# A change to a kernel

A Trainium2 kernel in raw Bass. Each change is traced through the code before it is run; then its result is given, and at the end why.

## The inputs

From the reference program:

~~~python
D_MODEL = 1024
BATCH = 1
SEQ = 1024
DEPTH = 2
DEC_BATCH = 8
DEC_SEQ = 4
PAST_LEN = 256
PAGE_SIZE = 128
N_MIXERS = 2
N_CONV_LAYERS = (DEPTH + 1) // 2
N_ATTN_LAYERS = DEPTH // 2
N_HEADS = 16
HEAD_DIM = D_MODEL // N_HEADS
CONV_WIDTH = 3
D_FF = 2816
Q_BLOCK = 128
NORM_EPS = 1e-6
SB_BIAS_MEAN = -6.0
kernel_name = "hybrid_shortconv_stickbreaking_convffn_step"
_drawn_inputs = setup_inputs
def setup_inputs(seed: int = 0) -> dict:
    key = jax.random.key(seed)
    ks = jax.random.split(key, 24)
    n_pages = PAST_LEN // PAGE_SIZE
    n_used = DEC_BATCH * n_pages
    n_pool = (5 * n_used + 3) // 4
    nrm = jax.random.normal
    f32 = jnp.float32
    d, w = D_MODEL, CONV_WIDTH
    perm = jax.random.permutation(ks[0], n_pool)[:n_used]
    page_table = perm.reshape(DEC_BATCH, n_pages).astype(jnp.int32)
    return {
        "x_prompt": nrm(ks[1], (BATCH, SEQ, d), f32),
        "x_sample": nrm(ks[2], (DEC_BATCH, DEC_SEQ, d), f32),
        "cache_k": nrm(ks[3], (N_ATTN_LAYERS, n_pool, PAGE_SIZE, N_HEADS, HEAD_DIM), f32),
        "cache_v": nrm(ks[4], (N_ATTN_LAYERS, n_pool, PAGE_SIZE, N_HEADS, HEAD_DIM), f32),
        "state_conv": nrm(ks[5], (N_CONV_LAYERS, DEC_BATCH, w - 1, d), f32),
        "state_ffn": nrm(ks[6], (DEPTH, DEC_BATCH, w - 1, D_FF), f32),
        "page_table": page_table,
        "norm_mix": 1.0 + 0.02 * nrm(ks[7], (DEPTH, d), f32),
        "norm_ffn": 1.0 + 0.02 * nrm(ks[8], (DEPTH, d), f32),
        "norm_final": 1.0 + 0.02 * nrm(ks[9], (d,), f32),
        "w_sc_in": nrm(ks[10], (N_CONV_LAYERS, d, 3 * d), f32) * d ** -0.5,
        "w_sc_dw": nrm(ks[11], (N_CONV_LAYERS, w, d), f32) * w ** -0.5,
        "w_sc_out": nrm(ks[12], (N_CONV_LAYERS, d, d), f32) * d ** -0.5,
        "w_qkv": nrm(ks[13], (N_ATTN_LAYERS, d, 3 * d), f32) * d ** -0.5,
        "w_o": nrm(ks[14], (N_ATTN_LAYERS, d, d), f32) * d ** -0.5,
        "sb_bias": SB_BIAS_MEAN + 0.5 * nrm(ks[19], (N_ATTN_LAYERS, N_HEADS), f32),
        "w_ffn_up": nrm(ks[15], (DEPTH, d, 2 * D_FF), f32) * d ** -0.5,
        "w_ffn_dw": nrm(ks[16], (DEPTH, w, D_FF), f32) * w ** -0.5,
        "b_ffn_dw": 0.01 * nrm(ks[17], (DEPTH, D_FF), f32),
        "w_ffn_down": nrm(ks[18], (DEPTH, D_FF, d), f32) * D_FF ** -0.5,
    }
def setup_inputs(seed=0):
    import zlib
    import numpy as np
    out = dict(_drawn_inputs(seed))
    spreads = {}
    factors = {'norm_final': 8.123,
     'sb_bias': 29.728,
     'b_ffn_dw': 8.0,
     'cache_k': 8.0,
     'cache_v': 8.0,
     'w_o': 8.0}
    for name, (base, spread) in spreads.items():
        noise = np.random.default_rng([zlib.crc32(name.encode()), seed]).standard_normal(out[name].shape)
        drawn = base * np.exp(spread * noise) if base else spread * noise
        out[name] = __import__('jax').numpy.asarray(drawn.astype(out[name].dtype))
    for name, factor in factors.items():
        out[name] = (out[name] * factor).astype(out[name].dtype)
    return out
~~~

## The kernel

This version passes the check below. Parts that the changes do not touch are left out, as marked.

~~~python
import concourse.bass as bass
from concourse import mybir
from contextlib import ExitStack
P = 128
D = 1024
KC = D // P
SEQ = 1024
NB, NT = 8, 4
NS = NB * NT
T = SEQ + NS
TJ = 3
TW = T // TJ
# ... lines 13 to 24 left out
T_QKV = T_FFN0 + N_FFN
# ... lines 26 to 28 left out
RAW, SPLIT = 2, 3
UNROLL = RAW * SPLIT
# ... lines 31 to 33 left out
TRIP_FILLS = 4 + KC
FULL = {}
FREE = {}
def _count():
    full, free = [0, 0], [0, 0]
    def phase(name, full0, full1, free0=None, free1=None):
        FULL[name] = tuple(full)
        FREE[name] = tuple(free)
        full[0] += full0
        full[1] += full1
        free[0] += full0 if free0 is None else free0
        free[1] += full1 if free1 is None else free1
# ... lines 46 to 48 left out
    phase("wo", KC // 2 - 1, KC // 2, KC // 2, KC // 2)
    phase("ffn1", (FFN_OUT - KC) // 2, (FFN_OUT - KC) // 2)
    phase("end", 0, 0)
_count()
M_SC, M_FFN = 0, (KC, KC + FC)
BLOCKS = TJ * KC
# ... lines 55 to 61 stand in the diff
B_SC_IN, B_SC_OUT, B_FFN0, B_WO, B_FFN1 = 0, TJ, 2 * TJ, 2 * TJ + BLOCKS, 3 * TJ + BLOCKS
TAKEN_FFN0, TAKEN_FFN1 = 0, BLOCKS
RING, QUAD_BANK, MEAN_BANK = 6, 6, 7
# ... lines 65 to 80 stand in the diff
WIDTH = [P * (i + 1) for i in TILE]
WIDE = [i >= 4 for i in TILE]
N_WIDE = sum(WIDE)
CHUNKS = 3 * TJ
PER_HEAD = 2 * STEPS
PER_TURN = 2 * (STEPS + N_WIDE)
PER_SECOND = 2 * N_WIDE
PER_VALUES = STEPS + N_WIDE
# ... lines 89 to 94 stand in the diff
    return 2 * (s + sum(WIDE[:s])) + 2 * u + h + 1
def values_done(s, u):
    if s < 0:
        return values_done(s + STEPS, u) - PER_VALUES
    return s + 1 + sum(WIDE[:s + u])
def second_done(s):
    return 2 * sum(WIDE[:s + 1])
def pair_count(pair, more=None):
    if more is None:
# ... lines 104 to 107 left out
def build(nc, x_in, weights, taps_sc, taps_ffn, state_sc, state_ffn, gains, bias_heads, bias_rows,
# ... lines 109 to 114 left out
    with ctx:
# ... lines 116 to 118 left out
        ctx.enter_context(nc.sbuf_tensor("arena", [P, arena // 4], f32))
# ... lines 120 to 134 left out
        h_hi = sb("h_hi", [P, KC, T], f32r)
        h_lo = sb("h_lo", [P, KC, T], f32r)
# ... lines 137 to 158 left out
        rstd = sb("rstd", [P, T])
# ... lines 160 to 166 left out
        total = sb("total", [P, T])
# ... lines 168 to 172 left out
        a_hi = sb("a_hi", [P, 2, 2, T], f32r)
        a_lo = sb("a_lo", [P, 2, 2, T], f32r)
# ... lines 175 to 202 left out
        bank = [ctx.enter_context(nc.psum_tensor(f"bank{n}", [P, 3 if n < 2 else 2, 512], f32)) for n in range(3)]
        out = [bank[0], bank[1]]
        spare = bank[2]
        def result(s):
            return out[s][:, :, 0:TW]
        score = [out[1][:, 0:2, :].rearrange("p a b -> p (a b)"), spare[:, :, :].rearrange("p a b -> p (a b)")]
        def wide(t):
            return t.rearrange("p (a b) -> p a b", a=TJ)
        def projected(n):
            return bank[n // 3][:, n % 3, 0:TW]
        def tokens(j):
# ... lines 214 to 219 stand in the diff
        def page_v(n, g):
            c = 4 * (n % 2) + 2 * g
            return pages_at[n // 2][:, c:c + 2, 512:1024]
        def square_of(nth, c):
            n = c % SQUARE_RING
            return (square + (c_gate if nth else y))[n // TJ][:, tokens(n % TJ)]
        def sem(name):
            return ctx.enter_context(nc.semaphore(name))
        raw_loaded = [sem(f"raw_loaded{n}") for n in range(RAW)]
        w_high = sem("w_high")
        w_split = sem("w_split")
# ... lines 231 to 236 left out
        taken = [sem("taken0"), sem("taken1")]
# ... lines 238 to 249 left out
        quads = sem("quads")
        quad_copied = sem("quad_copied")
        block_full = sem("block_full")
# ... lines 253 to 261 left out
        lin_taken = sem("lin_taken")
# ... lines 263 to 269 left out
        rstd_made = sem("rstd_made")
# ... lines 271 to 273 left out
        squared = sem("squared")
        summed = sem("summed")
# ... lines 276 to 282 left out
        a_ready = sem("a_ready")
# ... lines 284 to 290 left out
        turn_done = sem("turn_done")
        first_copied = sem("first_copied")
# ... lines 293 to 311 left out
        block = ctx.enter_context(nc.Block())
# ... lines 313 to 427 left out
        def _(pe):
            def three(o, w, c0, hi, lo, first, last, counts=False):
                mm = nc.tensor.matmul(o, w_hi[w][:, c0:c0 + P], hi, start=first, stop=False)
                if counts:
                    mm.then_inc(w_used, 1)
                nc.tensor.matmul(o, w_hi[w][:, c0:c0 + P], lo, start=False, stop=False)
                return nc.tensor.matmul(o, w_lo[w][:, c0:c0 + P], hi, start=False, stop=last)
            def mean_of(nth, j, n):
                pe.wait_ge(summed, summed_by(nth, j))
                nc.tensor.matmul(projected(n), mean[:, :], total[:, tokens(j)], start=True, stop=True).then_inc(mean_full, 1)
# ... lines 438 to 440 left out
            def last_mean(nth):
                pe.wait_ge(root_made, TJ * nth + 1)
                mean_of(nth, 2, 6)
            def linear(tile, ring, s, fill, midway=None):
                pe.wait_ge(w_split, tile + (RAW + 1))
                pe.wait_ge(taken[s], fill + 1)
                for k in range(KC):
                    for j in range(TJ):
                        mm = three(out[s][:, j, 0:TW], ring, k * P, h_hi[:, k, tokens(j)],
                                   h_lo[:, k, tokens(j)], k == 0, k == KC - 1, k == j == 0)
                    if midway is not None:
                        midway(k)
                mm.then_inc(full[s], 1)
            def first_linear(tile, s, fill, h_base):
                pe.wait_ge(w_split, tile + (RAW + 1))
                pe.wait_ge(taken[s], fill + 1)
                for j in range(TJ):
                    for k in range(KC):
                        pe.wait_ge(h_ready, h_base + j * KC + k + 1)
                        mm = three(out[s][:, j, 0:TW], tile % SPLIT, k * P, h_hi[:, k, tokens(j)],
                                   h_lo[:, k, tokens(j)], k == 0, k == KC - 1, k == j == 0)
                mm.then_inc(full[s], 1)
            def opening_tile():
                pe.wait_ge(taken[1], FREE["sc_in"][1] + 1)
                for j in range(TJ):
                    for k in range(KC + 1):
                        o = out[1][:, j, 0:TW]
                        if k < KC:
# ... lines 469 to 471 left out
                            mm = nc.tensor.matmul(o, w_hi[0][:, k * P:k * P + P], h_hi[:, k, tokens(j)], start=k == 0, stop=False)
                            if j == k == 0:
                                mm.then_inc(w_used, 1)
                        if k:
                            c0 = (k - 1) * P
                            pe.wait_ge(h_ready, j * KC + k)
                            nc.tensor.matmul(o, w_hi[0][:, c0:c0 + P], h_lo[:, k - 1, tokens(j)], start=False, stop=False)
                            if j == 0 and k == 1:
                                pe.wait_ge(first_half, 1)
                            if j == 0 and k == KC // 2 + 1:
                                pe.wait_ge(w_split, RAW + 1)
                            mm = nc.tensor.matmul(o, w_lo[0][:, c0:c0 + P], h_hi[:, k - 1, tokens(j)], start=False, stop=k == KC)
                mm.then_inc(full[1], 1)
            def second_tile():
                pe.wait_ge(second_high, 1)
                pe.wait_ge(taken[0], FREE["sc_in"][0] + 1)
                for j in range(TJ):
                    mm = nc.tensor.matmul(out[0][:, j, 0:TW], w_hi[1][:, 0:P], h_hi[:, 0, tokens(j)], start=True, stop=False)
                    if j == 0:
                        mm.then_inc(w_used, 1)
                    nc.tensor.matmul(out[0][:, j, 0:TW], w_hi[1][:, 0:P], h_lo[:, 0, tokens(j)], start=False, stop=False)
                pe.wait_ge(second_low, 1)
                for j in range(TJ):
                    nc.tensor.matmul(out[0][:, j, 0:TW], w_lo[1][:, 0:P], h_hi[:, 0, tokens(j)], start=False, stop=False)
                for k in range(1, KC):
# ... lines 497 to 504 stand in the diff
                pe.wait_ge(taken[s], fill + 1)
                for j in range(TJ):
                    for k in range(KC):
                        mm = three(out[s][:, j, 0:TW], tile % SPLIT, k * P, h_hi[:, k, tokens(j)],
                                   h_lo[:, k, tokens(j)], k == 0, k == KC - 1, k == j == 0)
                    mm.then_inc(block_full, 1)
            def tiles_of(name, tile0, h_base):
                for k in range(KC):
                    s = (k + 1) % 2
                    fill = FREE[name][s] + k // 2
                    if k == 0:
                        first_linear(tile0, s, fill, h_base)
                    elif k == KC - 1:
                        last_linear(tile0 + k, s, fill)
                    else:
                        linear(tile0 + k, (tile0 + k) % SPLIT, s, fill)
            def up(tile, ring0, k0, name, trip, h_base=None, norm=None):
                for n in range(4):
                    s = (k0 + n + 1) % 2
                    fill = trip * TRIP_FILLS + (FREE[name][s] + (k0 + n) // 2)
                    if n == 0 and h_base is not None:
                        first_linear(tile, s, fill, h_base)
                        means(norm)
                    else:
                        linear(tile + n, (ring0 + n) % SPLIT, s, fill,
                               (lambda k: k == 2 and last_mean(norm)) if n == 1 and norm is not None else None)
            def down(tile, ring0, k0, name, trip, slot, group, early_release):
                order = [(f, kk) for f in range(KC) for kk in range(2)]
# ... lines 533 to 535 left out
                for f, kk in order:
                    s = (k0 + f + 1) % 2
                    if f == 0:
                        pe.wait_ge(w_split, tile + (RAW + 1 + kk))
                        pe.wait_ge(a_ready, group * 2 + (3 + kk))
                    if kk == 0:
                        pe.wait_ge(taken[s], trip * TRIP_FILLS + (FREE[name][s] + (k0 + f) // 2 + 1))
                    for j in range(TJ):
                        mm = three(out[s][:, j, 0:TW], (ring0 + kk) % SPLIT, f * P,
                                   a_hi[:, slot, kk, j * TW:(j + 1) * TW],
                                   a_lo[:, slot, kk, j * TW:(j + 1) * TW], kk == 0, kk == 1,
                                   j == 0 and (f, kk) in (order[0], release))
# ... lines 548 to 582 stand in the diff
                name = f"ffn{layer}"
                t0 = (T_FFN0, T_FFN1)[layer]
                g0 = layer * PAIRS
                up(t0, t0, 0, name, 0, (H_FFN0, H_FFN1)[layer], (1, 3)[layer])
                for i in range(FFN_TRIPS):
# ... lines 588 to 596 left out
            for n in range(WARM):
                nc.tensor.matmul(projected(MEAN_BANK)[:, 0:P], mean[:, :], mean[:, :], start=True, stop=True)
            pe.wait_ge(made, 3)
            def sc_in(trip):
                for n in range(6):
                    s = (n + 1) % 2
                    tile, fill = trip * 6 + n, trip * 3 + (FREE["sc_in"][s] + n // 2)
                    if tile == 0:
                        opening_tile()
                    elif tile == 1:
                        second_tile()
# ... lines 608 to 614 stand in the diff
            ffn(0)
            def scores(count, s, par):
                i, width = TILE[s], WIDTH[s]
                pe.wait_ge(keep_done, count(PER_HEAD, 2 * s + 2))
                for n0 in range(0, width, 512):
                    n1 = min(n0 + 512, width)
# ... lines 621 to 627 left out
            def project(count, n, bank_n, chunks=range(KC), h_base=None):
                w, j = n // TJ, n % TJ
                ring = (T_QKV + w) % SPLIT
                for k in chunks:
                    if k == 0 and j == 0:
# ... lines 633 to 640 stand in the diff
                for h in range(2):
                    if u == 0:
                        pe.wait_ge(weighed, count(PER_HEAD, 2 * s + h + 2))
                    if u == 1:
                        pe.wait_ge(first_copied, count(PER_HEAD, 2 * s + h + 1 + FIRST_0))
                    elif s == 0:
                        pe.wait_ge(v_ready, count(2, 2))
                    elif WIDE[s - 1]:
                        pe.wait_ge(second_copied, count(PER_SECOND, second_done(s - 1) - 1 + h))
# ... lines 650 to 656 stand in the diff
                pe.wait_ge(lin_taken, count(CHUNKS, CHUNKS))
                pe.wait_ge(first_copied, count(PER_HEAD, FIRST_0))
                for b in range(QT):
                    mm = nc.tensor.transpose(turned[b // 4][:, b % 4 * P:(b % 4 + 1) * P],
                                             v_t[:, b * P:(b + 1) * P], ident[:, :])
                mm.then_inc(v_turned, 1)
            def values(count, s, u, new_values=False):
                i = TILE[s]
                if u == 0:
                    pe.wait_ge(first_copied, count(PER_HEAD, 2 * s + 2 + FIRST_0))
# ... lines 667 to 675 left out
                for b in blocks(s, u):
                    for h in range(2):
                        cols = slice(DH * h, DH * h + DH)
                        mm = nc.tensor.matmul(attended[cols, i % 4 * P:(i % 4 + 1) * P], v_rows[:, b, cols],
                                              w[h][:, b - 4 * u, :], start=b == 0, stop=b == i)
                mm.then_inc(pv_done, 1)
            def attend(count, after, par):
                for s in range(STEPS):
                    if s + 1 < STEPS:
                        scores(count, s + 1, par)
                    else:
                        pe.wait_ge(lin_taken, after(CHUNKS, 2 * TJ))
                        scores(after, 0, 1 - par)
                    if s == 0:
                        turn_v(count)
                    elif WIDE[s - 1]:
                        values(count, s - 1, 1)
                    ahead = {0: 6, STEPS - 1: KC}.get(s, 0)
                    if ahead:
                        pe.wait_ge(lin_taken, after(CHUNKS, s))
# ... lines 696 to 703 stand in the diff
                        project(after, s, 0, range(ahead, KC))
                    values(count, s, 0)
                    if WIDE[s]:
                        turn(count, s, 1)
            first = pair_count(0)
            for n in range(CHUNKS):
                if n < RING:
                    pe.wait_ge(block_taken, TAKEN_FFN0 + BLOCKS - RING + n + 1)
                else:
                    pe.wait_ge(lin_taken, n - TJ + 1)
# ... lines 714 to 720 stand in the diff
                    pe.wait_ge(lin_taken, 2 * TJ)
                    scores(first, 0, 0)
            for pair in range(KC - 1):
                attend(pair_count(pair), pair_count(pair + 1), pair % 2)
            def turn_new():
                pe.wait_ge(v_copied, KC)
                pe.wait_ge(att_out, 2 * (KC - 1) + OUT_0)
                for c in range(KC):
                    to = (sample_bank, attended)[c // 4]
                    mm = nc.tensor.transpose(to[0:NS, c % 4 * P:(c % 4 + 1) * P], v_s[:, c, :], ident[:, :])
                mm.then_inc(s_vturned, 1)
# ... lines 732 to 760 left out
            def sample_values(bp):
# ... lines 762 to 768 left out
                for page in range(PAGES):
                    for r in range(0, P, 32):
                        b, g = r // 64, r // 32 % 2
                        mm = nc.tensor.matmul(sample_bank[r:r + 32, :], w_ts[:, page, r:r + 32],
                                              page_v(2 * (bp % 2) + b, page)[:, g, :], start=False,
                                              stop=page == PAGES - 1, skip_group_check=True)
                mm.then_inc(s_full, 1)
            def sample_out(bp):
                pe.wait_ge(s_o_rows, bp + 1)
                for cc in range(KC // 2):
                    mm = nc.tensor.transpose(sample_bank[:, cc * P:(cc + 1) * P], o_rows[:, cc * P:(cc + 1) * P], ident[:, :])
                mm.then_inc(s_o_turned, 1)
# ... lines 781 to 806 left out
            sum_four(4, QUADS - 1)
            fold_mean(4, 2)
        @block.scalar
        def _(act):
            def act_op(o, i, func=ACT.Copy, **kw):
                return nc.scalar.activation(o, i, func, **kw)
# ... lines 813 to 816 left out
            def high(nth, f, j):
                act_op(h_hi[:, f, tokens(j)], x[:, f, tokens(j)], scale=gain[:, nth, f:f + 1]).then_inc(h_high, 1)
            def square_block(nth, f, j, nth_square):
                if nth_square >= 2:
                    act.wait_ge(summed, SUM_BASE[nth] + nth_square - 1)
# ... lines 822 to 831 stand in the diff
            def root(nth, j, n):
                act.wait_ge(mean_full, TJ * nth + j + 1)
                act_op(total[:, tokens(j)], projected(n), ACT.Sqrt, bias=eps[:, 0:1]).then_inc(root_made, 1)
            def roots(nth):
                for j in range(TJ):
                    root(nth, j, 6 + j % 2)
            def copy_gate(m):
                n, k = m % 2, 3 * m
                s = (k + 1) % 2
                act.wait_ge(convolved, m + 1)
                act.wait_ge(full[s], FULL["sc_in"][s] + k // 2 + 1)
                act_op(wide(c_gate[n][:, :]), result(s)).then_inc(taken[s], 1)
            def first_norm():
                act.preload_act_table(ACT.Sqrt)
                for j in range(TJ):
                    for f in range(KC):
                        act.wait_ge(x_loaded[f] if j == 0 else x_rest[j - 1][2 * f // KC], 16)
                        high(0, f, j)
                    if j == 1:
# ... lines 851 to 870 stand in the diff
                    s = (f + 1) % 2
                    act.wait_ge(taken[s], FREE[name][s] + f // 2 + 2)
                    if f >= 2:
                        act.wait_ge(summed, SUM_BASE[nth] + f - 1)
                    act_op(square[f % 2][:, :], x[:, f, :], ACT.Square).then_inc(squared, 1)
                for j in range(TJ):
                    act.wait_ge(block_full, base + j + 1)
# ... lines 878 to 883 left out
            def norm_of_ffn():
                act.preload_act_table(ACT.Sqrt)
                for c in range(BLOCKS):
                    act.wait_ge(block_taken, TAKEN_FFN0 + c + 1)
                    high(2, c % KC, c // KC)
                    square_in_ring(2, c)
                    if c in COPY_AT:
                        copy_sums(2, COPY_AT.index(c))
                    if c == ROOT_AT:
                        root(2, 0, MEAN_BANK)
                root(2, 1, MEAN_BANK)
                copy_sums(2, 2)
                root(2, 2, MEAN_BANK)
            def final_norm():
                act.preload_act_table(ACT.Sqrt)
                for c in range(BLOCKS):
# ... lines 900 to 902 left out
                    if f >= Y_BY_DVE[j]:
                        act_op(y_rows[:, f, tokens(j)], x[:, f, tokens(j)], scale=gain[:, 4, f:f + 1]).then_inc(y_gained, 1)
# ... lines 905 to 910 left out
            def split_mixed(ready, begun=0):
                for j in range(TJ):
                    for f in range(begun if j == 0 else 0, KC):
                        ready(f, j)
                        act_op(h_hi[:, f, tokens(j)], mixed[:, f, tokens(j)]).then_inc(h_high, 1)
            def split_early(chunks):
                act.wait_ge(s_scored, NB // 2)
                for f in chunks:
                    act_op(h_hi[:, f, tokens(0)], mixed[:, f, tokens(0)]).then_inc(h_high, 1)
            def samples(m, par, states, kept):
                tokens = ext[par][:, CW - 1 + SEQ:CW - 1 + T].rearrange("p (b t) -> p b t", t=NT)
                act_op(smp[par][:, :, CW - 1:], tokens).then_inc(smp_full, 1)
                act_op(smp[par][:, :, 0:CW - 1], states).then_inc(smp_full, 1)
                act_op(kept[:, 0:CW - 1], ext[par][:, SEQ:SEQ + CW - 1]).then_inc(smp_full, 1)
                act_op(kept[:, CW - 1:].rearrange("p (b t) -> p b t", t=CW - 1),
                       tokens[:, :, NT - CW + 1:]).then_inc(smp_full, 1)
            def ffn_chunk(m, par, chunk, layer, k, trip, slot, group):
                name = f"ffn{layer}"
                s = (k + 1) % 2
                act.wait_ge(taken[s], trip * TRIP_FILLS + (FREE[name][s] + k // 2 + 2))
# ... lines 931 to 960 left out
            act_op(bias_h[:, 1, :], bias_h[:, 0, :], scale=-1.0).then_inc(negated, 1)
            act_op(bias_r[:, 1:2], bias_r[:, 0:1], scale=-1.0).then_inc(negated, 1)
            for m in range(KC):
# ... lines 964 to 967 left out
                act.wait_ge(taken[s], FREE["sc_in"][s] + k // 2 + 2)
# ... lines 969 to 971 left out
            def mixed_ready(f, j):
                if f == 0:
                    act.wait_ge(block_full, B_SC_IN + j + 1)
# ... lines 975 to 977 left out
            act.wait_ge(taken[s], FREE["sc_in"][s] + (3 * (KC - 2) + 2) // 2 + 2)
# ... lines 979 to 986 left out
            def new_tokens(count, dst, src, copied):
                act_op(dst[:, ds(count(1, 0), 1), :].rearrange("p o t -> p (o t)"), src[:, SEQ:T]).then_inc(copied, 1)
            def bias_of(count, par):
                act_op(bias_pair[par][:, :, :], bias_h[:, :, ds(count(2, 0), 2)]).then_inc(pair_bias_set, 1)
                act.wait_ge(pair_bias_set, count(1, 1))
            def store_k(count, par):
                act.wait_ge(lin_taken, count(CHUNKS, TJ))
# ... lines 994 to 996 left out
            def keep_q(count, par):
                act.wait_ge(lin_taken, count(CHUNKS, 2 * TJ))
                new_tokens(count, q_s, q_t[par], q_copied)
            def store_v(count):
                act.wait_ge(lin_taken, count(CHUNKS, CHUNKS))
# ... lines 1002 to 1004 left out
            def sigmoids(count, s, par):
                for h in range(2):
# ... lines 1007 to 1009 left out
                    act.wait_ge(turn_done, count(PER_TURN, turns(before, int(WIDE[before]), h) + TURN_0))
                    act_op(beta[s % 2][h][:, 0:width], score[h][:, 0:width], ACT.Sigmoid,
                           bias=bias_pair[par][:, 0, h:h + 1]).then_inc(beta_done, 1)
                    act.wait_ge(scanned, count(PER_HEAD, 2 * s + h + 1))
                    act_op(keep[h][:, 0:width], score[h][:, 0:width], ACT.Sigmoid, scale=-1.0,
                           bias=bias_pair[par][:, 1, h:h + 1]).then_inc(keep_done, 1)
            def copy_first(count, s):
# ... lines 1017 to 1025 stand in the diff
                for h in range(2):
                    act.wait_ge(turn_done, count(PER_TURN, turns(s, 1, h) + TURN_0))
                    act_op(w_second[h][:, 0:n, :].rearrange("p a b -> p (a b)"),
                           turned[h][:, 0:n * P]).then_inc(second_copied, 1)
            def take_attended(count, s, u, half):
                act.wait_ge(pv_done, count(PER_VALUES, values_done(s, u) + VALUES_0))
                act_op(mixed[:, ds(count(1, 0), 1), 512 * half:512 * half + 512].rearrange("p o t -> p (o t)"),
                       attended).then_inc(att_out, 1)
            def attend(count, after, par):
                for s in range(STEPS):
# ... lines 1036 to 1039 left out
                    if s + 1 < STEPS:
                        sigmoids(count, s + 1, par)
                    elif after is not None:
                        bias_of(after, 1 - par)
                        sigmoids(after, 0, 1 - par)
# ... lines 1045 to 1047 left out
                    if s == 4 and after is not None:
                        store_k(after, 1 - par)
                    if s == STEPS - 1:
# ... lines 1051 to 1065 left out
            def copy_new():
                act.wait_ge(s_vturned, 1)
                for n, bank_n in enumerate((sample_bank, attended)):
                    act_op(v_new[:, 512 * n:512 * n + 512], bank_n[0:NS, :]).then_inc(s_vnew, 1)
            def sample_sigmoids(bp):
# ... lines 1071 to 1074 left out
                act_op(beta_s[:, :], z, ACT.Sigmoid, bias=bias_r[:, 0:1]).then_inc(s_beta, 1)
                act_op(keep_s[:, :], z, ACT.Sigmoid, scale=-1.0, bias=bias_r[:, 1:2]).then_inc(s_keep, 1)
            def sample_copy(bp):
# ... lines 1078 to 1081 left out
                act_op(w_ts[0:NS, PAGES, :], sample_bank[0:NS, PAST:PAST + P]).then_inc(s_wt, 1)
            def sample_rows(bp):
# ... lines 1084 to 1086 left out
                act_op(o_rows[:, :], sample_bank).then_inc(s_o_rows, 1)
# ... lines 1088 to 1130 left out
        def _(dve):
            V = nc.vector
            for s in range(2):
                dve.sem_inc(taken[s], 1)
# ... lines 1135 to 1139 left out
            dve.sem_inc(turn_done, TURN_0)
            dve.sem_inc(pv_done, VALUES_0)
            dve.sem_inc(first_copied, FIRST_0)
            dve.sem_inc(att_out, OUT_0)
            dve.sem_inc(a_ready, 2)
# ... lines 1145 to 1150 left out
            def low(nth, f, j):
                dve.wait_ge(h_high, H_BASE[nth] + KC * j + f + 1)
                V.scalar_tensor_tensor(h_lo[:, f, tokens(j)], x[:, f, tokens(j)], gain[:, nth, f:f + 1],
                                       h_hi[:, f, tokens(j)].bitcast(f32), ALU.mult, ALU.subtract).then_inc(h_ready, 1)
            def sum_block(nth, f, j, nth_sum):
                dve.wait_ge(squared, SQ_BASE[nth] + nth_sum + 1)
                if f == 0:
                    V.tensor_copy(total[:, tokens(j)], square[0][:, tokens(j)]).then_inc(summed, 1)
                else:
                    dve.wait_ge(summed, SUM_BASE[nth] + nth_sum)
                    V.tensor_tensor(total[:, tokens(j)], total[:, tokens(j)], square[f % 2][:, tokens(j)],
                                    ALU.add).then_inc(summed, 1)
            def invert(nth, j):
                dve.wait_ge(root_made, TJ * nth + j + 1)
                V.reciprocal(rstd[:, tokens(j)], total[:, tokens(j)]).then_inc(rstd_made, 1)
            def invert_all(nth):
                for j in range(TJ):
                    invert(nth, j)
                dve.wait_ge(rstd_made, TJ * (nth + 1))
            H_BASE = {0: H_SC_IN, 1: H_FFN0, 2: H_QKV, 3: H_FFN1}
            def first_norm():
                for j in range(TJ):
                    for f in range(KC):
# ... lines 1174 to 1190 stand in the diff
                    n = SUM_BASE[nth] + f
                    dve.wait_ge(squared, SQ_BASE[nth] + f + 1)
                    if f == 0:
                        V.tensor_copy(total[:, :], square[0][:, :]).then_inc(summed, 1)
                    else:
                        dve.wait_ge(summed, n)
                        V.tensor_tensor(total[:, :], total[:, :], square[f % 2][:, :], ALU.add).then_inc(summed, 1)
                f, added = KC - 1, TJ * (nth // 2)
                s = (f + 1) % 2
                for j in range(TJ):
                    dve.wait_ge(block_full, base + j + 1)
                    V.tensor_tensor(x[:, f, tokens(j)], x[:, f, tokens(j)], out[s][:, j, 0:TW], ALU.add).then_inc(x_added, 1)
# ... lines 1203 to 1207 left out
                dve.sem_inc(taken[s], 1)
                invert_all(nth)
            def add_block(base, c):
                j, f = c // KC, c % KC
                dve.wait_ge(block_full, base + c + 1)
                V.tensor_tensor(x[:, f, tokens(j)], x[:, f, tokens(j)], projected(RING_BANK[c % RING]), ALU.add).then_inc(block_taken, 1)
            def norm_of_ffn():
                for c in range(BLOCKS + 1):
# ... lines 1216 to 1219 left out
            def final_norm():
# ... lines 1221 to 1224 left out
                for j in range(1, TJ):
                    if j == TJ - 1:
                        invert(4, j)
                    dve.wait_ge(rstd_made, TJ * 4 + j + 1)
                    for f in range(Y_BY_DVE[j]):
                        V.scalar_tensor_tensor(y_rows[:, f, tokens(j)], x[:, f, tokens(j)], gain[:, 4, f:f + 1],
                                               rstd[:, tokens(j)], ALU.mult, ALU.mult).then_inc(y_made, 1)
# ... lines 1232 to 1236 left out
            def conv(m, par, tap):
                e, o = ext[par], y[par]
                V.tensor_scalar(o[:, 0:SEQ], e[:, 0:SEQ], tap(0), None, ALU.mult).then_inc(tapped, 1)
                dve.wait_ge(smp_full, m * 4 + 2)
                q, r = smp[par], y[par][:, SEQ:T].rearrange("p (b t) -> p b t", t=NT)
                V.tensor_scalar(r, q[:, :, 0:NT], tap(0), None, ALU.mult).then_inc(tapped, 1)
                for n in range(1, CW):
# ... lines 1244 to 1250 left out
                    last = V.scalar_tensor_tensor(r, q[:, :, n:n + NT], tap(n), r, ALU.mult, ALU.add)
# ... lines 1252 to 1300 left out
            V.tensor_tensor(rstd2[:, :], rstd[:, :], rstd[:, :], ALU.mult).then_inc(squared_rstd, 1)
            dve.wait_ge(squared_rstd, 1)
            def sc_in_chunk(i, n, last=False):
# ... lines 1304 to 1308 left out
                dve.wait_ge(taken[gate], i * 3 + (FREE["sc_in"][gate] + (k - 1) // 2 + 2))
                V.tensor_tensor(c_gate[n][:, :], c_gate[n][:, :], rstd2[:, :], ALU.mult).then_inc(c_scaled, 1)
                dve.wait_ge(c_scaled, m + 1)
                dve.wait_ge(full[s], i * 3 + (FULL["sc_in"][s] + k // 2 + 1))
                V.tensor_tensor(wide(ext[n][:, CW - 1:]), wide(c_gate[n][:, :]), result(s), ALU.mult).then_inc(taken[s], 1)
                dve.wait_ge(taken[s], i * 3 + (FREE["sc_in"][s] + k // 2 + 2))
# ... lines 1315 to 1318 left out
                V.tensor_tensor(y[n][:, :], y[n][:, :], rstd[:, :], ALU.mult).then_inc(y_scaled, 1)
                dve.wait_ge(y_scaled, m + 1)
                if last:
                    for j in range(TJ):
                        dve.wait_ge(block_full, B_SC_IN + j + 1)
                        V.tensor_tensor(mixed[:, m, tokens(j)], y[n][:, tokens(j)], out[s][:, j, 0:TW],
                                        ALU.mult).then_inc(mixed_made, 1)
                        split_mixed(H_SC_OUT, j)
                    dve.wait_ge(mixed_made, TJ)
                    dve.sem_inc(taken[s], 1)
                else:
                    dve.wait_ge(full[s], i * 3 + (FULL["sc_in"][s] + k // 2 + 1))
                    V.tensor_tensor(mixed[:, ds(m, 1), :].rearrange("p o (a b) -> p (o a) b", a=TJ),
                                    wide(y[n][:, :]), result(s), ALU.mult).then_inc(taken[s], 1)
# ... lines 1333 to 1340 left out
            def take(count, n, par, reuse):
                j = n % TJ
                block = slice(j * TW, (j + 1) * TW)
                if reuse is not None and n == 0:
                    dve.wait_ge(k_stored, reuse(16, 16))
                    dve.wait_ge(k_copied, reuse(1, 1))
                if reuse is not None and n == TJ:
                    dve.wait_ge(q_copied, reuse(1, 1))
                if reuse is not None and n == 2 * TJ:
# ... lines 1350 to 1362 stand in the diff
                    V.tensor_copy(v_rows[:, 4 * n:4 * n + 4, :].rearrange("p a b -> p (a b)"),
                                  turned[n]).then_inc(v_ready, 1)
            def weigh(count, s, h):
                n, width, w = 2 * s + h, WIDTH[s], beta[s % 2][h]
                dve.wait_ge(beta_done, count(PER_HEAD, n + 1))
# ... lines 1368 to 1370 left out
                V.tensor_tensor_scan(prod[:, width - 1:0:-1], back, back, 1.0,
                                     ALU.mult, ALU.bypass).then_inc(scanned, 1)
                dve.wait_ge(scanned, count(PER_HEAD, n + 3))
                V.tensor_tensor(w[:, 0:width - 1], w[:, 0:width - 1], prod[:, 1:width],
                                ALU.mult).then_inc(weighed, 1)
            def attend(count, after, par):
                for s in range(STEPS):
                    if s:
                        take(after, s - 1, 1 - par, count)
                    if s == 0:
                        copy_v(count)
                    if s + 1 < STEPS:
                        weigh(count, s + 1, 0)
                        weigh(count, s + 1, 1)
                    else:
                        take(after, s, 1 - par, count)
# ... lines 1387 to 1392 left out
            dve.wait_ge(rstd_made, TJ * 2 + 2)
# ... lines 1394 to 1396 left out
            dve.wait_ge(rstd_made, TJ * 3)
# ... lines 1398 to 1419 left out
            def sample_weigh(bp):
# ... lines 1421 to 1425 left out
                V.tensor_tensor_scan(prod_s[:, n - 1:0:-1], back, back, 1.0, ALU.mult, ALU.bypass).then_inc(s_scan, 1)
# ... lines 1427 to 1483 left out
    tokens = np.concatenate([a["x_prompt"].reshape(SEQ, D), a["x_sample"].reshape(NS, D)])
# ... lines 1485 to 1551 left out
~~~

## The check

Each version is built for the chip and then run in the instruction-level simulator with its race detector on. The run must end, and the outputs must be finite and agree with the reference within bounds. A version can fail by a data race, a semaphore race, a deadlock, NaN or inf, wrong values, a read of memory that it has not written, or a refusal by the build. The simulator fills memory that was never written with NaN and refuses most reads of bytes that still belong to an earlier tile. The race detector takes semaphore waits and drains, with what follows from them, as order. Queue order serves between TensorE's matmuls and transposes, except in the row-tile case below; on another engine it does not order a compute instruction's write after an earlier compute instruction's read, whatever the distance. It also counts as data races, when nothing orders them, two engines on one PSUM bank and 32-partition quadrant, reads included; two matmuls from different row tiles of one tiling mode into one bank and quadrant; and two Pool instructions in which different Q7 cores both read or both write the same 16 partitions, the cores being counted from each operand's start partition. A wait on an engine's compute instruction covers its earlier compute instructions. Most reads of SBUF or PSUM bytes last written under another tensor's name are refused, padding included.

## Change 1, to the kernel above

~~~diff
--- before.py
+++ after.py
@@ -55,7 +55,7 @@
 H_SC_IN, H_SC_OUT, H_FFN0, H_QKV, H_WO, H_FFN1 = (BLOCKS * n for n in range(6))
 SQUARES = (BLOCKS, KC - 1 + TJ, BLOCKS, KC - 1 + TJ, BLOCKS)
 SQ_BASE = [sum(SQUARES[:n]) for n in range(len(SQUARES))]
-SUMS = (TJ * (KC - 1), KC - 1 + TJ, 0, KC - 1 + TJ, 0)
+SUMS = (0, KC - 1 + TJ, 0, KC - 1 + TJ, 0)
 SUM_BASE = [sum(SUMS[:n]) for n in range(len(SUMS))]
 QUADS = BLOCKS // 4
 SQUARE_RING = 4 * TJ
@@ -65,16 +65,12 @@
 WARM = 9
 RING_BANK = [3, 4, 5, 0, 1, 2]
 FIRST_BANK = RING_BANK + [0, 1, 2]
-QUADS_IN = ((6, 10, 14, 18, 22), (6, 10, 14, 17, 22))
+QUADS_IN = ((10, 10, 18, 18), (10, 10, 17, 17, 22))
 MEANS_IN = ((16,), (14, 19))
 COPY_AT, ROOT_AT = (12, 20), 17
 FINAL_COPY_AT, FINAL_ROOT_AT = (12, 17), (15, 20)
 def summed_by(nth, j):
-    return SUM_BASE[nth] + ((KC - 1) * (j + 1) if nth == 0 else KC - 1 + j + 1)
-def adds(c):
-    return (KC - 1) * (c // KC) + c % KC
-def quad_base(nth):
-    return nth // 2 - 1
+    return SUM_BASE[nth] + (KC * (j + 1) if SUMS[nth] == BLOCKS else KC - 1 + j + 1)
 QT = SEQ // P
 STEPS = QT
 TILE = [QT - 1 - s for s in range(STEPS)]
@@ -89,6 +85,7 @@
 TURN_0, VALUES_0, FIRST_0, OUT_0 = 4, 5, 1, 1
 def blocks(s, u):
     return range(4 * u, min(4 * u + 4, TILE[s] + 1))
+USED_AT = ((1, KC - 1), (0, KC - 1), (1, 0))
 def turns(s, u, h):
     if s < 0:
         return turns(s + STEPS, u, h) - PER_TURN
@@ -214,6 +211,11 @@
             return slice(j * TW, (j + 1) * TW)
         turned = [out[0][:, 2, :], out[1][:, 2, :]]
         attended = out[0][:, 1, :]
+        late = out[1][:, 2, 0:TW]
+        def turned_to(s, h, n):
+            if s == STEPS - 1:
+                return turned[0][:, h * P:h * P + min(n, P)]
+            return turned[h][:, 0:n]
         sample_bank = out[0][:, 0, :]
         def page_k(n):
             return pages_at[n // 2][:, :, 2 * PG * (n % 2):2 * PG * (n % 2) + 2 * PG]
@@ -497,8 +499,10 @@
                     for j in range(TJ):
                         mm = three(out[0][:, j, 0:TW], 1, k * P, h_hi[:, k, tokens(j)],
                                    h_lo[:, k, tokens(j)], False, k == KC - 1)
-                    if k in (1, 4):
-                        mean_of(0, (1, 4).index(k), 6 + (1, 4).index(k))
+                    if k in (2, 4, 6):
+                        pair_of_sums(0, k // 2 - 1)
+                    if k in (3, 5):
+                        fold_mean(0, (3, 5).index(k))
                 mm.then_inc(full[0], 1)
             def last_linear(tile, s, fill):
                 pe.wait_ge(w_split, tile + (RAW + 1))
@@ -548,35 +552,45 @@
                     if kk == 1:
                         mm.then_inc(full[s], 1)
             def last_down(tile, name_after, group, base, nth, mean_after):
-                for kk in range(2):
-                    pe.wait_ge(w_split, tile + (RAW + 1 + kk))
-                    pe.wait_ge(a_ready, group * 2 + (3 + kk))
+                def half(c, kk):
+                    j, f = c // KC, c % KC
+                    return three(projected(RING_BANK[c % RING]), (tile + kk) % SPLIT, f * P, a_hi[:, 0, kk, tokens(j)],
+                                 a_lo[:, 0, kk, tokens(j)], kk == 0, kk == 1, (c, kk) in ((0, 0), (BLOCKS - 1, 1)))
+                pe.wait_ge(w_split, tile + (RAW + 1))
+                pe.wait_ge(a_ready, group * 2 + 3)
+                s = RING_BANK[0] // TJ
+                pe.wait_ge(taken[s], FREE[name_after][s] + 1)
+                for c in range(TJ):
+                    half(c, 0)
+                pe.wait_ge(w_split, tile + (RAW + 2))
+                pe.wait_ge(a_ready, group * 2 + 4)
                 for c in range(BLOCKS):
-                    j, f = c // KC, c % KC
-                    if c in (0, TJ):
+                    if c == TJ:
                         s = RING_BANK[c] // TJ
                         pe.wait_ge(taken[s], FREE[name_after][s] + 1)
                     if c >= RING:
                         pe.wait_ge(block_taken, base + c - RING + 1)
-                    for kk in range(2):
-                        mm = three(projected(RING_BANK[c % RING]), (tile + kk) % SPLIT, f * P, a_hi[:, 0, kk, tokens(j)],
-                                   a_lo[:, 0, kk, tokens(j)], kk == 0, kk == 1,
-                                   (c, kk) in ((0, 0), (BLOCKS - 1, 1)))
-                    mm.then_inc(block_full, 1)
-                    if c in QUADS_IN[nth // 4]:
-                        sum_four(nth, QUADS_IN[nth // 4].index(c))
+                    if c >= TJ:
+                        half(c, 0)
+                    half(c, 1).then_inc(block_full, 1)
+                    for n, after in enumerate(QUADS_IN[nth // 4]):
+                        if c == after:
+                            sum_four(nth, n)
                     if c in mean_after:
                         fold_mean(nth, mean_after.index(c))
             def sum_four(nth, n):
                 pe.wait_ge(squared, SQ_BASE[nth] + 4 * n + 4)
                 if n % 2 == 0 and n:
-                    pe.wait_ge(quad_copied, TJ * quad_base(nth) + n // 2)
+                    pe.wait_ge(quad_copied, TJ * (nth // 2) + n // 2)
                 for g in range(4):
                     mm = nc.tensor.matmul(projected(QUAD_BANK)[32 * g:32 * g + 32, :], mean[:, 0:32], square_of(nth, 4 * n + g),
                                           start=n % 2 == 0, stop=n % 2 == 1, skip_group_check=True)
                 mm.then_inc(quads, 1)
+            def pair_of_sums(nth, j):
+                sum_four(nth, 2 * j)
+                sum_four(nth, 2 * j + 1)
             def fold_mean(nth, j):
-                pe.wait_ge(quad_copied, TJ * quad_base(nth) + j + 1)
+                pe.wait_ge(quad_copied, TJ * (nth // 2) + j + 1)
                 pe.wait_ge(root_made, TJ * nth + j)
                 nc.tensor.matmul(projected(MEAN_BANK), fold[:, :], quad[:, :], start=True, stop=True).then_inc(mean_full, 1)
             def ffn(layer):
@@ -608,7 +622,7 @@
                     elif tile == N_SC_IN - 1:
                         last_linear(tile, s, fill)
                     else:
-                        linear(tile, n % SPLIT, s, fill, (lambda k: k == 1 and last_mean(0)) if tile == 2 else None)
+                        linear(tile, n % SPLIT, s, fill, (lambda k: k == 0 and fold_mean(0, 2)) if tile == 2 else None)
             for i in range(KC // 2):
                 sc_in(i)
             tiles_of("sc_out", T_SC_OUT, H_SC_OUT)
@@ -633,8 +647,9 @@
                         pe.wait_ge(w_split, count(3, T_QKV + w + (RAW + 1)))
                     if h_base is not None:
                         pe.wait_ge(h_ready, h_base + j * KC + k + 1)
-                    mm = three(projected(bank_n), ring, k * P, h_hi[:, k, j * TW:(j + 1) * TW],
-                               h_lo[:, k, j * TW:(j + 1) * TW], k == 0, k == KC - 1, j == k == 0)
+                    o = late if bank_n is None else projected(bank_n)
+                    mm = three(o, ring, k * P, h_hi[:, k, j * TW:(j + 1) * TW],
+                               h_lo[:, k, j * TW:(j + 1) * TW], k == 0, k == KC - 1, (j, k) == USED_AT[w])
                     if k == KC - 1:
                         mm.then_inc(lin_full, 1)
             def turn(count, s, u):
@@ -650,7 +665,7 @@
                     else:
                         pe.wait_ge(first_copied, count(PER_HEAD, 2 * (s - 1) + h + 1 + FIRST_0))
                     for b in blocks(s, u):
-                        mm = nc.tensor.transpose(turned[h][:, (b - 4 * u) * P:(b - 4 * u + 1) * P],
+                        mm = nc.tensor.transpose(turned_to(s, h, 4 * P)[:, (b - 4 * u) * P:(b - 4 * u + 1) * P],
                                                  beta[s % 2][h][:, b * P:(b + 1) * P], ident[:, :])
                     mm.then_inc(turn_done, 1)
             def turn_v(count):
@@ -696,8 +711,7 @@
                         project(after, s, 0, range(ahead))
                     turn(count, s, 0)
                     if s == STEPS - 1:
-                        pe.wait_ge(lin_taken, after(CHUNKS, STEPS))
-                        project(after, STEPS, 0)
+                        project(after, STEPS, None)
                     else:
                         if not ahead:
                             pe.wait_ge(lin_taken, after(CHUNKS, s))
@@ -714,7 +728,7 @@
                 project(first, n, FIRST_BANK[n], h_base=H_QKV if n < TJ else None)
                 if n == 0:
                     fold_mean(2, 1)
-                    sum_four(2, QUADS - 1)
+                    pair_of_sums(2, 2)
                 if n == 1:
                     fold_mean(2, 2)
                 if n == 2 * TJ:
@@ -822,10 +836,10 @@
                 act_op(square[f % 2][:, tokens(j)], x[:, f, tokens(j)], ACT.Square).then_inc(squared, 1)
             def square_in_ring(nth, c):
                 if c >= SQUARE_RING:
-                    act.wait_ge(quads, QUADS * quad_base(nth) + (c - SQUARE_RING) // 4 + 1)
+                    act.wait_ge(quads, QUADS * (nth // 2) + (c - SQUARE_RING) // 4 + 1)
                 act_op(square_of(nth, c), x[:, c % KC, tokens(c // KC)], ACT.Square).then_inc(squared, 1)
             def copy_sums(nth, j):
-                act.wait_ge(quads, QUADS * quad_base(nth) + 2 * (j + 1))
+                act.wait_ge(quads, QUADS * (nth // 2) + 2 * (j + 1))
                 if j:
                     act.wait_ge(mean_full, TJ * nth + j)
                 act_op(quad[:, :], projected(QUAD_BANK)).then_inc(quad_copied, 1)
@@ -851,20 +865,15 @@
                         act.wait_ge(raw_loaded[1], 16)
                         act_op(w_hi[1][:, :], raw[1][:, :]).then_inc(second_high, 1)
                 for c in range(BLOCKS):
-                    j, f = c // KC, c % KC
-                    if f == 0:
-                        to = total[:, tokens(j)]
-                    else:
-                        if c >= SQUARE_RING:
-                            act.wait_ge(summed, adds(c - SQUARE_RING))
-                        to = square_of(0, c)
-                    act_op(to, x[:, f, tokens(j)], ACT.Square).then_inc(squared, 1)
-                    if c == SQUARE_RING - 1:
-                        copy_gate(0)
-                    if c == 2 * KC + 1:
-                        root(0, 0, 6)
-                root(0, 1, 7)
-                root(0, 2, 6)
+                    square_in_ring(0, c)
+                    if c in (13, 21):
+                        copy_sums(0, (13, 21).index(c))
+                    if c == 19:
+                        root(0, 0, MEAN_BANK)
+                copy_gate(0)
+                root(0, 1, MEAN_BANK)
+                copy_sums(0, 2)
+                root(0, 2, MEAN_BANK)
             def norm_of_projection(nth, name, base):
                 act.preload_act_table(ACT.Sqrt)
                 for f in range(KC - 1):
@@ -1017,9 +1026,9 @@
                 n = len(blocks(s, 0))
                 act.wait_ge(pv_done, count(PER_VALUES, values_done(s - 1, 0) + VALUES_0))
                 for h in range(2):
-                    act.wait_ge(turn_done, count(PER_TURN, turns(s, 0, h) + TURN_0))
+                    act.wait_ge(turn_done, count(PER_TURN, turns(s, 0, 1 if s == STEPS - 1 else h) + TURN_0))
                     act_op(w_first[h][:, 0:n, :].rearrange("p a b -> p (a b)"),
-                           turned[h][:, 0:n * P]).then_inc(first_copied, 1)
+                           turned_to(s, h, n * P)).then_inc(first_copied, 1)
             def copy_second(count, s):
                 n = len(blocks(s, 1))
                 act.wait_ge(pv_done, count(PER_VALUES, values_done(s - 1 if s else 3 - STEPS, 1) + VALUES_0))
@@ -1174,17 +1183,7 @@
                         low(0, f, j)
                 dve.wait_ge(second_high, 1)
                 V.tensor_tensor(w_lo[1][:, :], raw[1][:, :], w_hi[1][:, :].bitcast(f32), ALU.subtract).then_inc(second_low, 1)
-                for c in range(BLOCKS):
-                    j, f = c // KC, c % KC
-                    dve.wait_ge(squared, c + 1)
-                    if f:
-                        dve.wait_ge(summed, adds(c) - 1)
-                        V.tensor_tensor(total[:, tokens(j)], total[:, tokens(j)], square_of(0, c), ALU.add).then_inc(summed, 1)
-                    if c == 2 * KC + 3:
-                        invert(0, 0)
-                invert(0, 1)
-                invert(0, 2)
-                dve.wait_ge(rstd_made, TJ)
+                invert_all(0)
             def norm_of_projection(nth, name, base):
                 for f in range(KC - 1):
                     add_x(f, name, f, 0)
@@ -1350,13 +1349,14 @@
                     dve.wait_ge(v_stored, reuse(16, 16))
                     dve.wait_ge(v_copied, reuse(1, 1))
                 bank_n = 0 if reuse is not None else FIRST_BANK[n]
+                o = late if reuse is not None and n == CHUNKS - 1 else projected(bank_n)
                 dve.wait_ge(lin_full, count(CHUNKS, n + 1))
                 if n // TJ == 1:
                     V.scalar_tensor_tensor(q_t[par][:, block], projected(bank_n), DH ** -0.5, rstd[:, block],
                                            ALU.mult, ALU.mult).then_inc(lin_taken, 1)
                 else:
                     dst = k_t[par] if n < TJ else v_t
-                    V.tensor_tensor(dst[:, block], projected(bank_n), rstd[:, block], ALU.mult).then_inc(lin_taken, 1)
+                    V.tensor_tensor(dst[:, block], o, rstd[:, block], ALU.mult).then_inc(lin_taken, 1)
             def copy_v(count):
                 dve.wait_ge(v_turned, count(1, 1))
                 for n in range(2):
~~~

### Trace

1. The hunks, in order.
- `SUMS[0]` goes from `TJ*(KC-1)` to 0.
- `QUADS_IN` is regrouped, `adds` and `quad_base` go, and `summed_by` changes.
- `USED_AT` moves the `w_used` increment of each qkv tile.
- `late` names PSUM bank 5 (`out[1][:, 2]`), and `turned_to` puts both heads of step 7 in bank 2.
- `second_tile` and tile 2 use `pair_of_sums` and `fold_mean` (banks 6 and 7).
- `last_down` starts three kk=0 halves early.
- `quads` and `quad_copied` use base `nth // 2`.
- `project`, `turn`, `copy_first` and `take` follow `late` and `turned_to`, and one `lin_taken` wait goes.
- ACT and DVE `first_norm` drop the DVE sum.

2. Bases. `SUM_BASE` becomes 0, 0, 10, 10, 20, since `KC-1+TJ` is 10. For nth 1 and 3, `summed_by` takes the branch `KC-1+j+1`, as before. The DVE no longer increments `summed` in norm 0, which agrees with base 0. With QUADS = 6, `quads` starts at 0, 6, 12 and `quad_copied` at 0, 3, 6 for nth 0, 2, 4. Each such norm makes six sums and three copies, so the counts agree.

3. Norm 0: can PE and ACT lock?
- ACT squares 0..11 freely. Square 12 needs `quads` 1, which comes at PE k=2, where `pair_of_sums(0,0)` needs 4 and then 8 squares.
- ACT copies at c=13 on `quads` 2.
- PE k=3 folds on `quad_copied` 1.
- PE k=4 needs that copy, 12 squares and then 16. Squares 16..19 need only `quads` 2.
- `root(0,0)` at c=19 needs `mean_full` 1. Square 20 needs `quads` 3, and the copy at 21 needs `quads` 4; k=4 gives both.
- PE k=5 needs `quad_copied` 2 and `root_made` 1.
- k=6 needs 20 and 24 squares, and square 23 needs only `quads` 3.
No cycle appears in this part.

4. The tail of norm 0. `copy_gate(0)` now follows all squares. It needs the opening tile, which needs none of this. Tile 2 on bank set 1 waits for `taken[1]` from it. `root(0,1)` has `mean_full` 2 from k=5, and `copy_sums(0,2)` has `quads` 6 from k=6. Then `fold_mean(0,2)` after k=0 of tile 2 gets `quad_copied` 3 and `root_made` 2, and `root(0,2)` follows. It ends.

5. Do squares in `y` survive? `square_of(0, c)` uses `square + y`, and PE is now the reader. The DVE writes `y` in `conv` only after `invert_all(0)`, hence after `root_made` 3. That follows `mean_full` 3, an increment on a matmul issued after every `sum_four(0, ·)`. The Trainium skill's TensorE page says matmuls start and complete in program order, so those reads are over. On ACT, reuse of a ring slot waits for `quads >= (c-12)//4+1`, the right group of four.

6. Banks 6 and 7 in norm 0. An even `sum_four` beyond 0 waits for `quad_copied`, so ACT has read bank 6. `fold_mean` waits for `root_made` j, so bank 7 has been read. `quad` is rewritten only after `mean_full` j. For nth 2, j=0, ACT already passed `mean_full` 3. Eight squares per token block go through `mean[:, 0:32]` into four quadrants, and `fold` combines them as it does for nth 2 and 4, so the arithmetic is the known one.

7. Are `fold` and `quad` ready that early? PE reads `fold` first in `second_tile`, after `pe.wait_ge(made, 3)`. What the three increments cover is in left-out lines, and so is the placement of both in the arena. Nothing printed shows a fault; this remains a residual risk. `quad` itself is written by ACT before each read.

8. `last_down`. Halves (0,0), (1,0), (2,0) open groups in banks 3, 4, 5, three separate banks, after `taken[1]`. Then kk=1 closes each. At c=3 `taken[0]` is awaited before banks 0..2. Each `block_full` comes from the kk=1 half, in block order. `w_used` still rises at (0,0) and (23,1), and by the last one every kk=0 half is over.

9. Regrouped quads, nth 2. After c=10, sums 0 and 1 need 8 squares, all before ring reuse. ACT copies at 12. PE folds at 16. After 18, sums 2 and 3 need 16 squares and the first copy. Square 20 needs `quads` 6+3, given there, and the copy at 20 needs 6+4. PE up to c=23 needs `block_taken` 18, which does not wait for a later PE step. After project n=0, `fold_mean(2,1)` precedes `pair_of_sums(2,2)`, so sum 4 finds `quad_copied` 5, and square 23 needs only sum 2. For nth 4, the pair at 17 needs square 15 and the copy made at c=12. ACT's copy at 17 follows square 17, whose `quads` need is 12+2. Sum 4 at 22 needs 20 squares and `quad_copied` 8. All are reachable.

10. `USED_AT`. A tile's increment must come after the previous tile's last matmul; later is still safe for the ring. Increments fall at n=1 (k=7), n=3 (k=7) and n=7 (k=0), once each per pair, so the totals hold. Tile w+2 is first needed three or more chunks past the increment of w: n=1 feeds n=6, n=3 feeds the next pair's n=0, n=7 feeds its n=3. The splitter's own queue is left out, so whether it has a blocking neighbour cannot be told.

11. `late`: is bank 5 free when PE writes it at step 7? Its last reader is ACT `copy_first` at s=6, h=1. `turn(count, 7, 0)` for h=1 waits for `first_copied` 2·6+1+1+1 = 15. That is the fourteenth copy plus FIRST_0, exactly that read, and it precedes `project(after, 8, None)` on the queue. The removed `lin_taken` wait guarded bank 0, which chunk 8 no longer uses. `scores` uses banks 3, 4 and 6, 7, not 5.

12. Bank 2 at step 7. Both heads write 128 columns, at 0 and 128. ACT copying head 0 while PE transposes head 1 would be a bank conflict. `copy_first` waits with `1 if s == STEPS - 1 else h`, i.e. turns(7,0,1) = 24, so both are finished. The copy width is n·P = 128, matching the slice.

13. After `late`. `take` reads `late` for n=8 only, when `reuse` is given, and the first pair keeps bank 2. The next PE write of bank 5 is `turn_v`, which waits for `lin_taken` of all 9 chunks. Where `attend` runs the next pair, the next write of bank 0 waits for `lin_taken` `after(CHUNKS, 0)`, which also covers chunk 7.

14. Every printed suspicion closed. The riskiest access is the matmul into `late`, ordered by the `first_copied` wait in `turn`; the next is the PE read of `y` squares, ordered through `root_made`. The remaining doubt is in unseen lines: `fold` at `made`, arena placement and the splitter's queue. The version is expected to pass.

Verdict before the run: it passes the check (chance of passing: 77 in 100).

### Result

The version passed the check. It also gave the right result on a Trainium2 chip.

## Why change 1 passed

A near version failed with a data race:

~~~text
PsumBankConflict: PSUM bank conflict (core 0): Activation READ(bank2) and the earlier PE WRITE(bank2) both use PSUM bank 6, partitions 0-31, and nothing orders them: the earlier instruction is PE instruction #136 and engine Activation is only synchronized with PE instructions through #126.
Prior Instruction I-907 :  PE Matmult wait:S[quad_copied]>=1 out=[dt.float32@bank2_set:[[1024, 32], [1, 352]]] in=[dt.float32@y0_86_set+704:[[1056, 128], [1, 352]], dt.float32@mean_60_set:[[128, 128], [1, 32]]] start_tensor_calc=True stop_tensor_calc=False tile_size=(128, 32) tile_position=(0, 0) 
[cut]
~~~

From that version to this one:

~~~diff
--- before.py
+++ after.py
@@ -500,8 +500,8 @@
                         mm = three(out[0][:, j, 0:TW], 1, k * P, h_hi[:, k, tokens(j)],
                                    h_lo[:, k, tokens(j)], False, k == KC - 1)
-                    if k in (2, 4, 7):
-                        pair_of_sums(0, (2, 4, 7).index(k))
-                    if k in (3, 6):
-                        fold_mean(0, k // 3 - 1)
+                    if k in (2, 4, 6):
+                        pair_of_sums(0, k // 2 - 1)
+                    if k in (3, 5):
+                        fold_mean(0, (3, 5).index(k))
                 mm.then_inc(full[0], 1)
             def last_linear(tile, s, fill):
@@ -623,5 +623,5 @@
                         last_linear(tile, s, fill)
                     else:
-                        linear(tile, n % SPLIT, s, fill, (lambda k: k == 1 and fold_mean(0, 2)) if tile == 2 else None)
+                        linear(tile, n % SPLIT, s, fill, (lambda k: k == 0 and fold_mean(0, 2)) if tile == 2 else None)
             for i in range(KC // 2):
                 sc_in(i)
@@ -867,7 +867,7 @@
                 for c in range(BLOCKS):
                     square_in_ring(0, c)
-                    if c in (11, 19):
-                        copy_sums(0, c // 10 - 1)
-                    if c == 2 * KC + 1:
+                    if c in (13, 21):
+                        copy_sums(0, (13, 21).index(c))
+                    if c == 19:
                         root(0, 0, MEAN_BANK)
                 copy_gate(0)
~~~

The break was easiest on PSUM bank 6 in norm 0: ACT copies it while PE refills it. ACT is ordered by `act.wait_ge(quads, QUADS * (nth // 2) + 2 * (j + 1))`. With `(13, 21).index(c)`, the copy at c = 21 has j = 1 and waits for `quads` 4, after sums 2 and 3.

In the near version, `copy_sums(0, c // 10 - 1)` gives 0 for 11 and also for 19. The second copy therefore waited only for `quads` 2 and skipped its `mean_full` wait. The message fits: the prior matmul waits on `quad_copied` 1, reads `y0` at +704 (square 8) and starts a group, so it is sum 2, g = 0. ACT is ordered through #126, likely `fold_mean(0, 0)`, which `root(0, 0, MEAN_BANK)` at c = 17 awaited; nine matmuls of k = 4 then lead to #136. The reader is likely the copy at c = 19.

The moved k values and positions are not what the message turns on. The rule is the check's bank and quadrant rule. The Trainium skill's PSUM page likewise makes such an overlap a collision on trn2; the near version on a chip is not run.

The trace in hindsight. The forecast was right. Step 3 decided it with "the copy at 21 needs `quads` 4", joined by step 6 on `quad_copied` for the refill of bank 6. Step 14 ranked `late` as riskiest, while the near failure lay in bank 6.

The recount agrees: bases 0, 0, 10, 10, 20; `quads` 3 for square 20; `first_copied` 15; turns(7,0,1) = 24.

Step 4 left unmentioned the wait on `convolved` in `copy_gate`; the lines that raise it before that point are not printed. Steps 7 and 10 rested on left-out lines (what `made` covers, the arena, the splitter's queue); the pass settles these for the simulator, and the chip run gave the right result.

To carry over. When a copy out of PSUM is scheduled at chosen loop positions and its index is computed from the position, evaluate the index at every position, then the semaphore value each copy awaits, against the refill of that bank.
